# A change to a kernel

A Trainium2 kernel in raw Bass for eight cores. Each change is traced through the code before it is run; then its result is given, and at the end why.

## The inputs

From the reference program:

~~~python
D_MODEL = 1024
BATCH = 8
SEQ = 2048
DEPTH = 1
DEC_BATCH = 128
DEC_SEQ = 1
PAST_LEN = 16384
PAGE_SIZE = 128
PLE_DIM = 256
MIX_WIDTH = D_MODEL
GLA_HEADS = 4
GLA_WIDTH = MIX_WIDTH // 2
GLA_DV = GLA_WIDTH // GLA_HEADS
GLA_DK = GLA_DV // 2
GLA_RANK = 16
GLA_GATE_NORM = 16.0
GLA_CHUNK = 64
CONV_WIDTH = MIX_WIDTH - GLA_WIDTH
CONV_GROUPS = 8
CONV_K = 3
D_FF = ((8 * D_MODEL // 3 + 127) // 128) * 128
EPS = 1e-6
N_NORMS = 8
SPLIT_SIZES = (GLA_HEADS * GLA_DK, GLA_HEADS * GLA_DK, GLA_WIDTH, GLA_WIDTH, GLA_RANK, CONV_WIDTH, CONV_WIDTH, CONV_WIDTH)
IN_COLS = sum(SPLIT_SIZES)
kernel_name = "hymba_gla_shortconv_macaron_decoder_step"
def setup_inputs(seed: int = 0) -> dict:
    key = jax.random.key(seed)
    ks = jax.random.split(key, 24)
    nrm = lambda k, shape, scale: jax.random.normal(k, shape, jnp.float32) * scale
    D = D_MODEL
    return {
        "x_prompt": nrm(ks[0], (BATCH, SEQ, D), 1.0),
        "x_sample": nrm(ks[1], (DEC_BATCH, DEC_SEQ, D), 1.0),
        "state_gla": nrm(ks[2], (DEPTH, DEC_BATCH, GLA_HEADS, GLA_DK, GLA_DV), 1.0),
        "state_conv": nrm(ks[3], (DEPTH, DEC_BATCH, CONV_K - 1, CONV_WIDTH), 1.0),
        "p_prompt": nrm(ks[4], (DEPTH, BATCH, SEQ, PLE_DIM), 1.0),
        "p_sample": nrm(ks[5], (DEPTH, DEC_BATCH, DEC_SEQ, PLE_DIM), 1.0),
        "norm_g": 1.0 + nrm(ks[6], (DEPTH, N_NORMS, D), 0.05),
        "w_in": nrm(ks[7], (DEPTH, D, IN_COLS), D ** -0.5),
        "w_gate_up": nrm(ks[8], (DEPTH, GLA_RANK, GLA_HEADS * GLA_DK), GLA_RANK ** -0.5),
        "b_gate": nrm(ks[9], (DEPTH, GLA_HEADS * GLA_DK), 0.1),
        "gla_norm_g": 1.0 + nrm(ks[10], (DEPTH, GLA_DV), 0.05),
        "conv_w": nrm(ks[11], (DEPTH, CONV_K, CONV_WIDTH), CONV_K ** -0.5),
        "w_out": nrm(ks[12], (DEPTH, MIX_WIDTH, D), MIX_WIDTH ** -0.5),
        "ffn1_gate": nrm(ks[13], (DEPTH, D, D_FF), D ** -0.5),
        "ffn1_up": nrm(ks[14], (DEPTH, D, D_FF), D ** -0.5),
        "ffn1_down": nrm(ks[15], (DEPTH, D_FF, D), D_FF ** -0.5),
        "ffn2_gate": nrm(ks[16], (DEPTH, D, D_FF), D ** -0.5),
        "ffn2_up": nrm(ks[17], (DEPTH, D, D_FF), D ** -0.5),
        "ffn2_down": nrm(ks[18], (DEPTH, D_FF, D), D_FF ** -0.5),
        "w_ple_proj": nrm(ks[19], (DEPTH, PLE_DIM, D), PLE_DIM ** -0.5),
        "w_ple_gate": nrm(ks[20], (DEPTH, D, D), D ** -0.5),
    }
~~~

## The kernel

This version passes the check below. Parts that the changes do not touch are left out, as marked.

~~~python
import contextlib
import numpy as np
import concourse.bass as bass
import concourse.mybir as mybir
from concourse.bass_utils import run_bass_kernel_spmd
F32 = mybir.dt.float32
F32R = mybir.dt.float32r
AF = mybir.ActivationFunctionType
ALU = mybir.AluOpType
NCORES = 8
D = 1024
SEQ = 2048
NS = 16
DFF = 2816
NJ = DFF // 128
# ... lines 16 to 18 left out
TILES = [344] * 6
AHEAD = 6.0
RUN = 20.0
URGE = 2.0
# ... lines 23 to 28 stand in the diff
C_W = 392
C_OD, C_OV, C_UN, C_LN, C_NI = 0, 128, 256, 384, 512
CR_W = 640
class Ref:
# ... lines 33 to 35 left out
class Buf:
    def __init__(self, name, t, P, W):
        self.name, self.t, self.P, self.W = name, t, P, W
    def v(self, lo, hi, p0=0, p1=None, r=False, a=None, sl=None):
        p1 = self.P if p1 is None else p1
        ap = self.t[p0:p1, lo:hi]
        if r:
            ap = ap.bitcast(F32R)
        if a is not None:
            ap = ap.rearrange("p (a b) -> p a b", a=a)
            if sl is not None:
                ap = ap[:, :, sl[0]:sl[1]]
        return Ref(self.name, lo, hi, ap)
class Op:
    __slots__ = ("eng", "fn", "reads", "writes", "kw", "before", "after", "prio", "due")
    def __init__(self, eng, fn, reads, writes, kw, prio):
        self.eng, self.fn, self.reads, self.writes, self.kw, self.prio = eng, fn, reads, writes, kw, prio
        self.before, self.after, self.due = set(), [], None
class Prog:
    def __init__(self, nc, stack):
        self.nc, self.stack = nc, stack
        self.streams = {e: [] for e in ("pe", "act", "dve", "pool", "sp")}
# ... lines 58 to 60 left out
        self.known = {e: {} for e in self.streams}
        self.recs = {}
        self.out_tokens = []
        self.psum_names = set()
        self.done = {}
        self.free = {e: 0.0 for e in self.streams}
        self.link = 0.0
# ... lines 68 to 73 stand in the diff
    def psum(self, name):
        t = self.stack.enter_context(self.nc.psum_tensor("ps_" + name, [128, 512], F32))
        self.psum_names.add(name)
        return Buf(name, t, 128, 512)
    def _deps_read(self, r, deps, eng):
        ps = r.base in self.psum_names
        for rec in self.recs.get(r.base, []):
            if ps or (rec[0] < r.hi and r.lo < rec[1]):
                if rec[2] is not None:
                    deps.add(rec[2])
                if ps:
                    for k_, v_ in rec[3].items():
                        if not (k_[0] == "e" and k_[1] == eng):
                            deps.add((k_[0], k_[1], v_))
    def _deps_write(self, w, deps):
        ps = w.base in self.psum_names
        for rec in self.recs.get(w.base, []):
            if ps or (rec[0] < w.hi and w.lo < rec[1]):
                if rec[2] is not None:
# ... lines 93 to 95 left out
    def _split(self, base, lo, hi):
        out = []
        for rec in self.recs.setdefault(base, []):
            cuts = [rec[0]] + [x for x in (lo, hi) if rec[0] < x < rec[1]] + [rec[1]]
            for p, q in zip(cuts[:-1], cuts[1:]):
                out.append([p, q, rec[2], dict(rec[3])])
        self.recs[base] = out
        return out
    def _reg_read(self, r, tok):
        k_ = (tok[0], tok[1])
        at = r.lo
        for rec in sorted(self._split(r.base, r.lo, r.hi), key=lambda x: x[0]):
            if rec[0] < r.hi and r.lo < rec[1]:
                rec[3][k_] = max(rec[3].get(k_, 0), tok[2])
                if rec[0] > at:
                    self.recs[r.base].append([at, rec[0], None, {k_: tok[2]}])
                at = max(at, rec[1])
        if at < r.hi:
            self.recs[r.base].append([at, r.hi, None, {k_: tok[2]}])
    def _reg_write(self, w, tok):
        lst = [rec for rec in self._split(w.base, w.lo, w.hi) if not (w.lo <= rec[0] and rec[1] <= w.hi)]
        lst.append([w.lo, w.hi, tok, {}])
        self.recs[w.base] = lst
    def ready(self, eng, reads, writes):
        deps = set()
        for r in reads:
            self._deps_read(r, deps, eng)
        for w in writes:
            self._deps_write(w, deps)
        return max([self.done.get(d, 0.0) for d in deps if not (d[0] == "e" and d[1] == eng == "pe")] + [0.0]) + 0.1
# ... lines 126 to 135 left out
    def blocked(self, reads, writes):
        return any(self.clash(reads, writes, o) for o in self.pending)
    def op(self, eng, fn, reads=(), writes=(), **kw):
        reads, writes = list(reads), list(writes)
        if eng in ("pe", "pool"):
            self.settle([o for o in self.pending if self.clash(reads, writes, o)])
            return self.emit_op(eng, fn, reads, writes, **kw)
        new = Op(eng, fn, reads, writes, kw, self.prio)
        for o in self.pending:
            if self.clash(reads, writes, o):
                new.before.add(o)
                o.after.append(new)
        self.pending.append(new)
# ... lines 149 to 153 left out
    def emit_pending(self, o):
# ... lines 155 to 157 left out
        self.emit_op(o.eng, o.fn, o.reads, o.writes, **o.kw)
    def pick(self):
        best = None
        for o in self.pending:
            if o.before:
                continue
            if o.due is None:
                o.due = self.ready(o.eng, o.reads, o.writes)
            t = max(o.due, self.free[o.eng])
            tab = o.kw.get("table")
            turn = SWITCH if tab is not None and tab != self.table else 0.0
            key = (t + turn if o.due > self.free[o.eng] + 0.15 else self.free[o.eng], o.due - o.prio + turn)
            if best is None or key < best[0]:
# ... lines 171 to 176 stand in the diff
        for w in writes:
            self._deps_write(w, deps)
        if dma is None:
            self.seq[eng] += 1
            tok = ("e", eng, self.seq[eng])
# ... lines 182 to 187 left out
        start = max([self.free[eng]] + [self.done.get(d, 0.0) + 0.1 for d in deps if not (d[0] == "e" and d[1] == eng == "pe")])
        width = writes[0].hi - writes[0].lo if writes else 512
        if dma is None:
            if dur is None:
                dur = 0.19 + 0.00094 * min(width, 1376)
            if table is not None and table != self.table:
                dur += 1.28
                self.table = table
            self.free[eng] = start + dur
            self.done[tok] = start + dur
        else:
            self.free[eng] = start + (0.53 if eng == "pool" else 0.06)
            if eng == "pool":
# ... lines 201 to 205 left out
        for d in deps:
            key = (d[0], d[1])
            if d[0] == "e" and d[1] == eng and eng == "pe":
                continue
            if self.known[eng].get(key, 0) >= d[2]:
                continue
            need[key] = max(need.get(key, 0), d[2])
        for key, val in need.items():
            self.known[eng][key] = val
        self.streams[eng].append((sorted(need.items()), fn, tok, ndma))
# ... lines 216 to 219 left out
        if is_output:
            self.out_tokens.append(tok)
        return tok
    def finish_waits(self, eng="sp"):
        need = {}
        for d in self.out_tokens:
            key = (d[0], d[1])
            need[key] = max(need.get(key, 0), d[2])
        self.streams[eng].append((sorted(need.items()), None, None, 0))
    def emit(self, block):
# ... lines 230 to 232 left out
        def run(engname, e):
            for waits, fn, tok, ndma in prog.streams[engname]:
                for key, val in waits:
                    e.wait_ge(sem(key), val)
                if fn is None:
                    continue
                res = fn(e)
                if tok[0] == "e":
                    ins = res[-1] if isinstance(res, (list, tuple)) else res
                    ins.then_inc(prog.esem[tok[1]], 1)
                else:
                    lst = res if isinstance(res, (list, tuple)) else [res]
                    assert len(lst) == ndma
                    for ins in lst:
                        ins.then_inc(prog.dsem[tok[1]], 16)
        @block.tensor
        def _(e):
            run("pe", e)
        @block.scalar
        def _(e):
            run("act", e)
        @block.vector
        def _(e):
            run("dve", e)
        @block.gpsimd
        def _(e):
            run("pool", e)
        @block.sync
        def _(e):
            run("sp", e)
class Tile:
    def __init__(self, idx, t0, n, ns):
# ... lines 265 to 268 left out
        while lo < self.npr:
            hi = min(self.npr, lo + 128)
            self.chunks.append((lo, hi))
            lo = hi
        o = {}
        o["om"] = 0
# ... lines 275 to 284 left out
class Stream:
    def __init__(self, name, h, xn, W, rs, rq, sq, sb):
        self.name, self.h, self.xn, self.W, self.rs, self.rq, self.sq, self.sb = name, h, xn, W, rs, rq, sq, sb
        self.wi = 0
# ... lines 289 to 293 left out
        self.rel = 0
        self.nsq = 0
        self.work = 0.0
        self.end = 0.0
# ... lines 298 to 303 stand in the diff
        return nc.dram_tensor(name, list(shape), F32, kind="ExternalInput").ap()
    def dout(name, shape):
        return nc.dram_tensor(name, list(shape), F32, kind="ExternalOutput").ap()
    x_d = din("x", (D, NTOK))
# ... lines 308 to 311 left out
    csr_d = din("csr", (128, CR_W))
# ... lines 313 to 317 left out
    fA_d = [din(f"f{f}a", (NJ * 128, 2048)) for f in (1, 2)]
# ... lines 319 to 323 left out
    wg_d = din("wg", (2 * 128, 2048))
    wo_d = din("wo", (4 * 128, 2048))
    wpp_d = din("wpp", (4 * 128, 512))
    wpg_d = din("wpg", (4 * 128, 2048))
# ... lines 328 to 334 left out
    for i, n in enumerate(TILES):
        tiles.append(Tile(i, t0, n, NS if i == len(TILES) - 1 else 0))
# ... lines 337 to 340 left out
    with contextlib.ExitStack() as stack:
        P = Prog(nc, stack)
        cst = P.sbuf("cst", 128, C_W)
        csr = P.sbuf("csr", 128, CR_W)
# ... lines 345 to 359 left out
        banks = [P.psum(f"bank{i}") for i in range(8)]
        streams = []
        for i, nm in enumerate("AB"):
            streams.append(Stream(nm, P.sbuf("h" + nm, 128, 8 * NMAX), P.sbuf("xn" + nm, 128, 8 * NMAX),
                                  P.sbuf("W" + nm, 128, WMAX), P.sbuf("rs" + nm, 128, NMAX), P.sbuf("rq" + nm, 128, NMAX),
                                  P.sbuf("sq" + nm, 128, max(4 * NMAX, 1024)), banks[i]))
        for s_ in streams:
            s_.rT = P.sbuf("rT" + s_.name, 128, 4)
            s_.tg = [P.sbuf("tg%d" % i + s_.name, 128, NMAX) for i in range(2)]
            s_.uc = ucxs[streams.index(s_)]
# ... lines 370 to 378 left out
        held = set()
        cur = [streams[0]]
        last = {}
        def nb(hold=False):
            b = min((b_ for b_ in banks[2:] if b_.name not in held),
                    key=lambda b_: (P.blocked([], [b_.v(0, 512)]), P.ready("pe", [], [b_.v(0, 512)]), last.get(b_.name, 0)))
            rot["bank"] += 1
            last[b.name] = rot["bank"]
            if hold:
                held.add(b.name)
            return b
        def hold():
            while 6 - len(held) < 2:
                yield None
            return nb(True)
        def drop(b):
            held.discard(b.name)
# ... lines 396 to 399 left out
        def dma_in(eng, name, dst, src):
            P.op(eng, lambda e: e.dma_start(out=dst.ap, in_=src), writes=[dst], dma=name)
        def dma_out(name, dst_ap, src):
            P.op("sp", lambda e: e.dma_start(out=dst_ap, in_=src.ap), reads=[src], dma=name, is_output=True)
        def mms(groups, cover, extra=()):
            def fn(e):
                for out, pairs, first, last in groups:
                    n_ = len(pairs)
                    for i, (a, b) in enumerate(pairs):
                        ins = e.matmul(out.ap, a.ap, b.ap, start=(first and i == 0), stop=(last and i == n_ - 1))
                return ins
# ... lines 411 to 413 left out
                    rd += [a, b]
            us = sum(max(0.06 if a.ap.shape[-1] <= 16 else 0.111, (g[0].hi - g[0].lo) * 0.456e-3) for g in groups for a, b in g[1])
            P.op("pe", fn, reads=rd, writes=[cover], dur=us)
# ... lines 417 to 422 stand in the diff
                    ins = e.transpose(out.ap, in_.ap, idn.ap)
                return ins
            rd = []
            for _, i, d in items:
                rd += [i, d]
            P.op("pe", fn, reads=rd, writes=[cover], dur=0.25 * len(items))
        def act(out, in_, func, bias=None, scale=None):
            kw, rd = {}, [in_]
            for k, v in (("bias", bias), ("scale", scale)):
                if v is not None:
                    kw[k] = v.ap if isinstance(v, Ref) else v
                    if isinstance(v, Ref):
                        rd.append(v)
            table = "silu" if func in (AF.Silu, AF.Tanh) else "ln" if func in (AF.Ln, AF.Exp) else None
            P.op("act", lambda e: e.activation(out=out.ap, in_=in_.ap, func=func, **kw), reads=rd, writes=[out], table=table)
        def tt(out, in0, in1, op, eng="dve"):
            P.op(eng, lambda e: e.tensor_tensor(out=out.ap, in0=in0.ap, in1=in1.ap, op=op), reads=[in0, in1], writes=[out])
# ... lines 440 to 444 left out
        def ts(out, in0, s1, s2, op0, op1):
            rd = [in0] + ([s1] if isinstance(s1, Ref) else [])
            sc = s1.ap if isinstance(s1, Ref) else s1
            if op1 is None:
# ... lines 449 to 451 left out
        def cp(out, in_, eng="dve"):
            if eng == "act":
                act(out, in_, AF.Copy)
            else:
                P.op(eng, lambda e: e.tensor_copy(out=out.ap, in_=in_.ap), reads=[in_], writes=[out])
        def memset(ref, val=0.0, eng="dve"):
            P.op(eng, lambda e: e.memset(ref.ap, val), writes=[ref])
        ident = lambda k=128: cst.v(C_ID, C_ID + k, 0, k)
        eps1 = cst.v(C_EPS, C_EPS + 1)
# ... lines 461 to 463 left out
        def halves(d, blk):
            return [(d, blk, 0, 1024), (d, blk, 1024, 2048)]
        def ffn_w(f):
            o = []
            for j in range(NJ):
                o += [(fA_d[f], j, 1024, 2048), (fA_d[f], j, 0, 1024)]
            return o + [(fB_d[f], mh, 0, 1408) for mh in range(16)]
        def mix_w(smp):
            o = halves(wg_d, 0) + halves(wg_d, 1)
# ... lines 473 to 480 left out
            for m2 in range(4):
                o += halves(wo_d, m2)
            return o
        def ple_w():
            o = []
            for m2 in range(4):
                o += halves(wpg_d, m2) + [(wpp_d, m2, 0, 512)]
# ... lines 488 to 493 left out
        wst = {"issued": 0, "pos": 0}
        def pump(limit=None):
            freed = min(s.rel for s in streams)
            while wst["issued"] < len(order):
                i = wst["issued"]
                if i - freed >= NWS or (limit is not None and i >= limit):
                    return
                d, blk, w0, w1 = order[i]
                words = w1 - w0
                lo = wst["pos"]
                if lo + words > RW:
                    lo = 0
                if any(place[k][0] < lo + words and lo < place[k][1] for k in range(freed, i)):
                    return
                place.append((lo, lo + words))
                wst["pos"] = lo + words
                wst["issued"] += 1
                dst = WR.v(lo, lo + words, r=True)
                src = d[blk * 128:(blk + 1) * 128, w0:w1]
                P.op("pool", (lambda o, s: lambda e: e.dma_start(out=o.ap, in_=s))(dst, src), reads=gate0 if i == 2 else (), writes=[dst],
                     dma=f"ws{i % NWS}")
        def get(S, d, blk, w0=0):
            i = S.wi
            assert order[i][0] is d and order[i][1] == blk and order[i][2] == w0, (i, blk)
            while True:
                pump()
                if i < wst["issued"]:
                    break
                yield None
            S.wi += 1
            base, top = place[i]
            w = lambda lo, hi: WR.v(base + lo, base + hi, r=True)
            w.all = WR.v(base, top)
            return w
        def release(S):
            S.rel = S.wi if S.pin is None else min(S.wi, S.pin)
            pump()
        def later(fn, prio=0.0):
            keep, P.prio = P.prio, P.prio + prio
            fn()
# ... lines 534 to 538 left out
        def xv(S, c, n, r=True):
            return S.W.v((10 + c) * n, (11 + c) * n, r=r) if S.far else S.xn.v(c * n, (c + 1) * n, r=r)
        def raw(S, c, n, w=1, r=True):
# ... lines 542 to 550 left out
        def wv_(S, T, name, lo, hi, p0=0, p1=128, r=True, **kw):
            return S.W.v(T.o[name] + lo, T.o[name] + hi, p0, p1, r=r, **kw)
# ... lines 553 to 556 left out
        def pe(reads, writes=(), hot=False):
            return (list(reads), list(writes), hot)
# ... lines 559 to 561 left out
        def nsq(S, n, pair=False):
# ... lines 563 to 569 left out
        def stat(S, q, n, first, last):
            mm(S.sb.v(0, n), [(csr.v(C_OD, C_OD + 128, r=True), q)], first, last)
        def rsq(S, n, dst, eps):
            t = ta().v(0, n)
            P.prio = URGE
            act(t, S.sb.v(0, n), AF.Ln, bias=eps)
            act(dst.v(0, n), t, AF.Exp, scale=-0.5)
            P.prio = 0.0
        def flush(S, n, pend, seen, total, keep=0):
            while len(pend) > keep:
# ... lines 580 to 586 stand in the diff
                flush(S, n, pend, seen, total)
            rsq(S, n, S.rq, eps)
            nxt, cnt = [], [0]
            def add_pair(c):
                u = raw(S, c, n, 2)
                un = raw(S, c, n, 2, r=False)
                hp = S.h.v(c * n, (c + 2) * n)
                tt(two(u, n), two(un, n), both(S.rq.v(0, n), n), ALU.mult)
                tt(hp, hp, un, ALU.add)
            for c in range(0, 8, 2):
# ... lines 597 to 602 stand in the diff
                q = nsq(S, n, True)
                act(q, hp, AF.Square)
                for k in range(2):
                    act(xv(S, c + k, n), hv(S, c + k, n), AF.Identity, scale=gvec(gpre, c + k))
                nxt += [half_of(q, n, 0), half_of(q, n, 1)]
# ... lines 608 to 616 stand in the diff
                flush(S, n, pend, seen, total)
            return q
        def evac(S, T, m, bank, g, half, pend, seen, total):
            n = T.n
            at = lambda k: S.sq.v(k * n, (k + 1) * n)
            q = slot(S, (0, 1, 1, 2, 2, 3, 3, 0)[m], n, pend, seen, total)
# ... lines 623 to 627 left out
            if m == 3:
                tt(S.sq.v(0, n, r=True), at(0), at(1), ALU.add)
                pend.append(S.sq.v(0, n, r=True))
            if m == 5:
                pend.append(S.sq.v(2 * n, 3 * n, r=True))
            if m > 5:
                pend.append(q)
        def unit(S, w, n, lo, bank, hold=True):
            yield pe([xall(S, n), w.all], [bank.v(0, n)])
            mm(bank.v(0, n), [(w(lo + k * 128, lo + (k + 1) * 128), xv(S, k, n)) for k in range(8)])
# ... lines 638 to 640 left out
        def ffn(S, T, f, gpost, gnext, fetch=None, early=None):
            n = T.n
            hid = lambda j: hid_slot(S, j, n)
            enter_stage(S, n, 16 * NJ + 176)
            for j in range(NJ):
                if early is not None and j >= 8 and j < 16:
                    early(S, T, j - 8)
# ... lines 648 to 661 stand in the diff
                    act(t, t, AF.Silu)
                    drop(bg_)
                def gated(j=j, bu_=bu_, t=t):
                    tt(hid(j), bu_.v(0, n), t, ALU.mult)
                    drop(bu_)
                later(gate)
                later(gated)
            pend, seen = [], [0]
            for m in range(8):
                bk = yield from hold()
                for half in range(2):
                    w = yield from get(S, fB_d[f], 2 * m + half)
                    yield pe([hid(half * 11 + kk) for kk in range(11)] + [w.all] + (pend if half else []), [bk.v(0, n)])
                    if half:
                        flush(S, n, pend, seen, 5)
                    mm(bk.v(0, n), [(w(kk * 128, (kk + 1) * 128), hid(half * 11 + kk)) for kk in range(11)],
                       first=(half == 0), last=(half == 1))
                    release(S)
                def out(m=m, bk=bk):
                    evac(S, T, m, bk, gpost, True, pend, seen, 5)
                    drop(bk)
                    if m == 4:
                        t = ta().v(0, n)
                        act(t, S.rs.v(0, n), AF.Ln)
                        q = slot(S, 1, n, pend, seen, 5)
                        act(q, t, AF.Exp, scale=-2.0, bias=lneps)
                        pend.append(q)
# ... lines 689 to 695 stand in the diff
        def conv_unit(S, T, c, k):
            n = T.n
            if k == 0:
                while T.idx > 0 and not conv_done[T.idx - 1][c]:
                    yield None
            d, w0 = ((wca_d, 0), (wca_d, 1024), (wcb_d, 0))[k]
            w = yield from get(S, d, c, w0)
            b_ = yield from hold()
            yield from unit(S, w, n, 0, b_)
            release(S)
            u = S.uc
            if k == 0:
                tt(u.v(2, 2 + n), b_.v(0, n), S.rq.v(0, n), ALU.mult)
            elif k == 1:
                tt(u.v(2, 2 + n), b_.v(0, n), u.v(2, 2 + n), ALU.mult)
            else:
                conv_tail(S, T, c, b_)
            drop(b_)
# ... lines 714 to 716 left out
        def conv_tail(S, T, c, bb):
            n, npr = T.n, T.npr
            u = S.uc
            w0, w1, w2 = (sm.v(1 + c * 3 + j, 2 + c * 3 + j) for j in range(3))
            y1, y2 = tb(), tb()
            cp(u.v(0, 2), carry.v(c * 2, c * 2 + 2), "act")
            act(y1.v(0, npr), u.v(0, npr), AF.Identity, scale=w0)
# ... lines 724 to 726 left out
            if T.ns:
                c0 = scb.v(c * 2 * NS, c * 2 * NS + NS)
                c1 = scb.v(c * 2 * NS + NS, (c + 1) * 2 * NS)
                us = u.v(2 + npr, 2 + n)
                act(y1.v(npr, n), c0, AF.Identity, scale=w0)
                stt(y2.v(npr, n), c1, w1, y1.v(npr, n), ALU.mult, ALU.add)
                stt(y1.v(npr, n), us, w2, y2.v(npr, n), ALU.mult, ALU.add)
                cp(cso.v(c * 2 * NS, c * 2 * NS + NS), c1)
                cp(cso.v(c * 2 * NS + NS, (c + 1) * 2 * NS), us)
            tt(y1.v(0, n), y1.v(0, n), S.rs.v(0, n), ALU.mult)
            tt(wv_(S, T, "om", (4 + c) * n, (5 + c) * n), bb.v(0, n), y1.v(0, n), ALU.mult)
            conv_done[T.idx][c] = True
        def gla_norm(bo, w, osq_ref, eng="act"):
            bq = nb()
            mm(bq.v(0, w), [(csr.v(C_OV, C_OV + 128, r=True), osq_ref)])
            tl = ta().v(0, w)
            act(tl, bq.v(0, w), AF.Ln, bias=eps1)
# ... lines 744 to 748 left out
        def mixer(S, T):
# ... lines 750 to 758 left out
            bk = yield from hold()
            yield pe([xall(S, n)], [bk.v(0, n)])
            mm(bk.v(0, n, 0, 16), [(wrs.v(c * 16, (c + 1) * 16, r=True), xv(S, c, n)) for c in range(8)])
            tt(W.v(o["kz"], o["kz"] + n, 0, 16, r=True), bk.v(0, n, 0, 16), S.rs.v(0, n, 0, 16), ALU.mult)
# ... lines 763 to 772 stand in the diff
                    act(wv_(S, T, "om", i * n, (i + 1) * n), t, AF.Silu)
                    drop(bk)
                later(out)
            bt = yield from hold()
# ... lines 777 to 783 left out
            for k, (lo, hi, smp) in enumerate(secs):
                c = hi - lo
                bk = nb()
                mm(bk.v(0, 256, 0, c), [(W.v(o["kz"] + lo, o["kz"] + hi, 0, 16, r=True), wgu.v(0, 256, r=True))])
# ... lines 788 to 794 left out
                sps.append(mk)
# ... lines 796 to 800 left out
            E2 = wv_(S, T, "E", 0, 2 * n, r=False)
            I2 = wv_(S, T, "Einv", 0, 2 * n, r=False)
            I2r = wv_(S, T, "Einv", 0, 2 * n)
            for pp in range(2):
                bk = nb()
                groups = []
                for k, (lo, hi, smp) in enumerate(secs):
                    c = hi - lo
                    col = C_NI if smp else C_UN
                    groups.append((bk.v(lo, hi), [(sps[k](pp * 128, (pp + 1) * 128, c), csr.v(col, col + c, 0, c, r=True))], True, True))
                mms(groups, bk.v(0, n))
                act(wv_(S, T, "Einv", pp * n, (pp + 1) * n), bk.v(0, n), AF.Exp, scale=-1.0)
                act(wv_(S, T, "E", pp * n, (pp + 1) * n), bk.v(0, n), AF.Exp)
            yield from conv_chunk(S, T, 1)
            tt(two(I2r, n), two(I2, n), both(S.rs.v(0, n), n), ALU.mult)
            for pp in range(2):
                w = yield from get(S, wkq_d, 0, pp * 1024)
                bk = yield from hold()
                yield from unit(S, w, n, 0, bk)
                release(S)
                tt(wv_(S, T, "kt", pp * n, pp * n + npr), bk.v(0, npr), wv_(S, T, "Einv", pp * n, pp * n + npr, r=False), ALU.mult)
                if ns:
                    tt(wv_(S, T, "kt", pp * n + npr, (pp + 1) * n), bk.v(npr, n), S.rs.v(npr, n), ALU.mult)
                drop(bk)
            tt(two(I2r, n), two(E2, n), both(S.rs.v(0, n), n), ALU.mult)
            for pp in range(2):
                w = yield from get(S, wkq_d, 1, pp * 1024)
                bk = yield from hold()
                yield from unit(S, w, n, 0, bk)
                release(S)
                for hh in range(2):
                    hd, p0 = 2 * pp + hh, hh * 64
                    stt(wv_(S, T, "qtz", hd * n, hd * n + npr, p0, p0 + 64), bk.v(0, npr, p0, p0 + 64), 0.125,
                        wv_(S, T, "Einv", pp * n, pp * n + npr, p0, p0 + 64, r=False), ALU.mult, ALU.mult)
                    if ns:
                        stt(wv_(S, T, "qtz", hd * n + npr, (hd + 1) * n, p0, p0 + 64), bk.v(npr, n, p0, p0 + 64), 0.125,
                            S.rs.v(npr, n, p0, p0 + 64), ALU.mult, ALU.mult)
                drop(bk)
            def vrow(k, lo_, hi_, c):
                if secs[k][2]:
                    return vts.v(lo_, hi_, 0, c, r=True)
                return wv_(S, T, "vt", k * 512 + lo_, k * 512 + hi_, 0, c)
            for h2 in range(2):
                w = yield from get(S, wv_d, h2)
                for k, (lo, hi, smp) in enumerate(secs):
                    c = hi - lo
                    bk = yield from hold()
                    yield pe([w.all], [bk.v(0, 256)])
                    mm(bk.v(0, 256, 0, c), [(S.xn.v(kk * n + lo, kk * n + hi, r=True), w(kk * 256, (kk + 1) * 256)) for kk in range(8)])
                    if k == len(secs) - 1:
                        release(S)
# ... lines 852 to 855 left out
            def kz_build(lo, hi):
                c = hi - lo
                bt = nb()
                transposes([(bt.v(pp * 128, (pp + 1) * 128, 0, c), wv_(S, T, "kt", pp * n + lo, pp * n + hi, r=False), ident()) for pp in range(2)],
# ... lines 860 to 864 left out
            def step_a(s):
                lo, hi = T.chunks[s]
                c = hi - lo
                ba = nb()
                mms([(ba.v(hd * 128, hd * 128 + c, 0, c), [(wv_(S, T, "kt", (hd // 2) * n + lo, (hd // 2) * n + hi),
# ... lines 870 to 879 left out
            def step_c(s, am):
# ... lines 881 to 884 left out
                bo, bu = nb(True), nb()
                mms([(bo.v(hd * 128, hd * 128 + c), [(Sr[k % 2].v((hd // 2) * 128, (hd // 2 + 1) * 128, r=True),
                                                     wv_(S, T, "qtz", hd * n + lo, hd * n + hi)),
# ... lines 888 to 903 left out
            def step_d(s, bo, oq):
                lo, hi = T.chunks[s]
                c = hi - lo
                bq = nb()
                mm(bq.v(0, 4 * c), [(csr.v(C_OV, C_OV + 128, r=True), oq.v(512, 512 + 4 * c, r=True))])
                tl = ta().v(0, 4 * c)
                act(tl, bq.v(0, 4 * c), AF.Ln, bias=eps1)
# ... lines 911 to 926 left out
            if last_pass:
                for c in range(2, 4):
                    yield from conv_chunk(S, T, c)
                if ns:
                    S.pin = S.wi
                sgs = []
                for k in range(4):
                    w = yield from get(S, sg_d, 0, k * 1024)
                    sgs.append(w)
                    release(S)
# ... lines 937 to 939 left out
            def piece():
                for v in sg:
                    if v == "unit":
# ... lines 943 to 945 left out
            if ns:
                go = True
                for _ in range(2 * NS):
# ... lines 949 to 951 left out
            for s in range(nch):
                lo, hi = T.chunks[s]
                yield pe([wv_(S, T, "kt", 0, 2 * n), wv_(S, T, "qtz", 0, 4 * n)])
                am = step_a(s)
                if prev is not None:
# ... lines 957 to 968 left out
            if T.idx == len(tiles) - 1:
                dma_out("o_glap", glap_d.rearrange("a p v -> p a v"), Sst.v(0, 256, a=2))
                bk = nb()
# ... lines 972 to 975 left out
                for j in range(2):
                    bk = nb()
                    transposes([(bk.v(c * 128, (c + 1) * 128, 0, NS), cso.v(c * 2 * NS + j * NS, c * 2 * NS + (j + 1) * NS), ident()) for c in range(4)],
                               bk.v(0, 512))
                    t = tb()
# ... lines 981 to 999 stand in the diff
            kz_build(npr, n)
            kept = S.sq.v(0, 512, 0, NS, r=True)
            act(kept, W.v(o["kz"], o["kz"] + 512, 0, NS), AF.Copy)
# ... lines 1003 to 1018 left out
            for g in range(ng):
                yield "unit"
# ... lines 1021 to 1023 left out
                for pp in range(2):
                    sg, sn = decay(g, pp)
                    bk = yield from hold()
                    base = (g % 2) * 1024
                    prs = []
                    for hh in range(2):
                        hd = 2 * pp + hh
                        rv = S.xn.t[0:NS, base:base + 512 * G].bitcast(F32R).rearrange("p (a b) -> p a b", a=G)[:, :, hd * 128:(hd + 1) * 128]
                        prs.append((S.sq.v(pp * 256 + hh * 128, pp * 256 + (hh + 1) * 128, 0, NS, r=True),
                                    Ref(S.xn.name, base, base + 512 * G, rv)))
                    yield pe([S.xn.v(base, base + 512 * G)], [bk.v(0, 256)])
                    mm(bk.v(0, 256), prs)
                    tt(sg, sn, bk.v(0, 256), ALU.add)
                    drop(bk)
                    new.append((sg, sn))
                yield "unit"
                for pp in range(2):
# ... lines 1041 to 1043 left out
                    for b in range(G):
# ... lines 1045 to 1048 left out
                        groups.append((bo.v(col, col + 2), [(WR.v(sg.lo + b * 128, sg.lo + (b + 1) * 128, r=True), q2)], True, True))
# ... lines 1050 to 1054 left out
            yield "unit"
            yield pe([oq])
            t2 = gla_norm(bo, 64, oq)
            for hd in range(4):
                pp, hh = hd // 2, hd % 2
                src = t2.t[:, 0:64].rearrange("p (a b c) -> p a b c", a=2, b=NS)[:, pp, :, hh]
                P.op("dve", (lambda a_, b_, c_: lambda e: e.tensor_tensor(out=a_, in0=b_, in1=c_, op=ALU.mult))(
                    W.t[:, hd * n + npr:(hd + 1) * n].bitcast(F32R), W.t[:, hd * n + npr:(hd + 1) * n], src),
                    reads=[W.v(hd * n + npr, (hd + 1) * n), t2.v(0, 64)], writes=[W.v(hd * n + npr, (hd + 1) * n)])
        def load_p(S, T):
            for k2 in range(2):
                dma_in("pool", "pin%d%s" % (k2, S.name), wv_(S, T, "p", k2 * T.n, (k2 + 1) * T.n), p_d[k2 * 128:(k2 + 1) * 128, T.t0:T.t0 + T.n])
# ... lines 1067 to 1070 left out
        def load_x(S, T):
            for c in range(8):
                dst = S.W.v((10 + c) * T.n, (11 + c) * T.n, r=True)
                dma_in("pool", "xin%d%s" % (c, S.name), dst, x_src(T, c))
# ... lines 1075 to 1080 stand in the diff
                tt(q, hv(S, c, n), hv(S, c, n), ALU.mult)
                nxt.append(q)
# ... lines 1083 to 1091 stand in the diff
            flush(S, n, pend, seen, 8)
            rsq(S, n, S.rq, eps4)
            for c in range(8):
                def leave(c=c):
                    om = S.W.v(c * n, (c + 1) * n)
                    stt(S.W.v(c * n, (c + 1) * n, r=True), om, gvec(7, c), S.rq.v(0, n), ALU.mult, ALU.mult)
                    tt(hv(S, c, n), hv(S, c, n), om, ALU.add)
                    dma_out("oy%d%s" % (c, S.name), y_d[c * 128:(c + 1) * 128, T.t0:T.t0 + n], hv(S, c, n))
                later(leave, LEAVE)
        def ple(S, T, N):
            n = T.n
            enter_stage(S, n, 80)
            pend, seen = [], [0]
            bx, xq, xseen = None, [], [0]
            if N is not None:
                bx = yield from hold()
            def xsum(keep):
                while len(xq) > keep:
                    mm(bx.v(0, n), [(csr.v(C_OD, C_OD + 128, r=True), xq.pop(0))], xseen[0] == 0, xseen[0] == 7)
                    xseen[0] += 1
            def xprep(c):
                xr = S.W.v((10 + c) * n, (11 + c) * n)
                q = S.W.v((18 + c % 4) * n, (19 + c % 4) * n, r=True)
                act(q, xr, AF.Square)
                ts(S.W.v((10 + c) * n, (11 + c) * n, r=True), xr, gvec(0, c), None, ALU.mult, None)
                xq.append(q)
            for m in range(8):
# ... lines 1119 to 1131 stand in the diff
                    xprep(m)
                yield pe([wp_.all, wv_(S, T, "p", 0, 2 * n)], [bp_.v(0, n)])
                mm(bp_.v(0, n), [(wp_((q * 2 + k) * 128, (q * 2 + k + 1) * 128), wv_(S, T, "p", k * n, (k + 1) * n)) for k in range(2)])
                if q == 1:
                    release(S)
                t = tgate(S, n)
                def gate(bg_=bg_, t=t):
                    tt(t, bg_.v(0, n), S.rs.v(0, n), ALU.mult)
                    act(t, t, AF.Tanh, scale=0.5)
                    drop(bg_)
                def out(m=m, bp_=bp_, t=t):
                    omr = lambda r: S.W.v(m * n, (m + 1) * n, r=r)
                    stt(omr(True), t, 1.0, bp_.v(0, n), ALU.add, ALU.mult)
                    drop(bp_)
                    flush(S, n, pend, seen, 8, 3)
                    sqr = nsq(S, n)
                    act(sqr, omr(False), AF.Square)
                    pend.append(sqr)
                later(gate)
                later(out)
            if N is None:
                yield from turn(S, T, pend, seen)
# ... lines 1154 to 1158 left out
            act(t, bx.v(0, n), AF.Ln, bias=eps1)
# ... lines 1160 to 1163 left out
            S.tail = lambda: turn(S, T, pend, seen)
        def stream_prog(S, mine):
            yield from enter(S, mine[0])
            for k, T in enumerate(mine):
# ... lines 1168 to 1170 left out
                def fetch(T=T, N=N):
                    load_p(S, T)
                    if N is not None:
# ... lines 1174 to 1177 left out
        for c in range(8):
            load_h(streams[0], tiles[0], c)
        dma_in("sp", "c_cst", cst.v(0, C_W), cst_d[:, :])
        dma_in("pool", "c_csr", csr.v(0, CR_W, r=True), csr_d[:, :])
        pump(2)
        for c in range(8):
            load_h(streams[1], tiles[1], c)
        gate0 = [streams[1].h.v(0, 8 * tiles[1].n)]
        memset(Sst.v(0, 256))
# ... lines 1187 to 1192 stand in the diff
        def step(k):
            cur[0] = streams[k]
            P.prio = 0.0
            try:
                asks[k] = next(progs[k])
            except StopIteration:
                alive[k] = False
                asks[k] = None
                streams[k].rel = len(order)
                pump()
        steps = 0
        while any(alive) or P.pending:
            for k in range(2):
                if alive[k] and asks[k] is None:
                    step(k)
            now = P.free["pe"]
            soon = P.pick()
            if soon is not None and soon[1] <= now + LOOK:
# ... lines 1211 to 1213 left out
            for k in range(2):
                if not alive[k] or asks[k] is None:
                    continue
                rd, wr, hot = asks[k]
                if P.blocked(rd, wr):
                    continue
                r = P.ready("pe", rd, wr)
                if r <= now:
                    lead = streams[0].work - streams[1].work
                    if streams[0].stage != streams[1].stage:
                        want = k == 1
                    else:
                        want = (k == 0) == (lead < AHEAD or streams[0].end - streams[0].work < RUN)
# ... lines 1227 to 1229 left out
                if best is None or rank < best[0]:
                    best = (rank, k)
            if soon is not None and (best is None or (best[0][0] == 1 and soon[1] <= best[0][1])):
                P.emit_pending(soon[2])
                continue
            if best is None:
                steps += 1
                assert steps < 100000, "both streams wait"
                continue
            step(best[1])
            if steps == 0 and streams[0].wi == 1:
                steps = 1
                dma_in("sp", "c_sm", sm.v(0, 16), sm_d[:, :])
                dma_in("sp", "c_bg", bgb.v(0, 256), bg_d[:, :])
                dma_in("sp", "c_sc", scb.v(0, 4 * 2 * NS), sc_d[:, :])
                dma_in("pool", "c_wgu", wgu.v(0, 256, r=True), wgu_d[:, :])
                dma_in("pool", "c_wr", wrs.v(0, 128, r=True), wr_d[:, :])
        assert all(s.wi == len(order) for s in streams)
# ... lines 1248 to 1253 left out
def _prep_shared(inp):
# ... lines 1255 to 1257 left out
    csr = np.zeros((128, CR_W), f32)
    cst[:, C_ID:C_ID + 128] = np.eye(128)
    csr[:, C_OD:C_OD + 128] = 1.0 / D
    csr[:, C_OV:C_OV + 128] = 1.0 / 128
    tri = np.triu(np.ones((128, 128)))
    csr[:, C_UN:C_UN + 128] = tri * (-1.0 / 16)
    csr[:, C_LN:C_LN + 128] = (1.0 - tri) * (-1.0 / 16)
    cst[:, C_MK:C_MK + 128] = tri
    csr[:, C_NI:C_NI + 128] = np.eye(128) * (-1.0 / 16)
# ... lines 1267 to 1271 left out
    sh["csr"] = csr
# ... lines 1273 to 1307 left out
def kernel(**inputs):
# ... lines 1309 to 1311 left out
    for c in range(NCORES):
# ... lines 1313 to 1319 left out
        in_maps.append(m)
# ... lines 1321 to 1332 left out
~~~

## The check

Each version is built for the chip and then run in the instruction-level simulator with its race detector on. The run must end, and the outputs must be finite and agree with the reference within bounds. A version can fail by a data race, a semaphore race, a deadlock, NaN or inf, wrong values, a read of memory that it has not written, or a refusal by the build. The simulator fills memory that was never written with NaN and refuses most reads of bytes that still belong to an earlier tile.

## Change 1, to the kernel above

~~~diff
--- before.py
+++ after.py
@@ -23,6 +23,7 @@
 LOOK = 0.4
 LEAVE = -20.0
 SWITCH = 4.0
+WARM = 0.6
 NWS = 20
 COMPUTE = ("pe", "act", "dve", "pool")
 C_ID, C_MK, C_ONE, C_EPS = 0, 128, 256, 384
@@ -68,6 +69,7 @@
         self.table = None
         self.pending = []
         self.prio = 0.0
+        self.warm = None
     def sbuf(self, name, P, W):
         t = self.stack.enter_context(self.nc.sbuf_tensor("sb_" + name, [P, W], F32))
         return Buf(name, t, P, W)
@@ -171,6 +173,12 @@
                 best = (key, t, o)
         return best
     def emit_op(self, eng, fn, reads=(), writes=(), dma=None, ndma=1, is_output=False, dur=None, table=None):
+        if eng == "pe" and self.warm is not None:
+            idle = self.ready("pe", reads, writes) - self.free["pe"]
+            if idle > WARM:
+                fill, self.warm = self.warm, None
+                fill(WARM * idle)
+                self.warm = fill
         deps = set()
         for r in reads:
             self._deps_read(r, deps, eng)
@@ -298,6 +306,7 @@
         self.stage = 0
         self.far = False
         self.tail = None
+        self.lead = []
 def build_program():
     nc = bass.Bass("TRN2", target_bir_lowering=False)
     def din(name, shape):
@@ -417,6 +426,19 @@
             cur[0].work += us
         def mm(out, pairs, first=True, last=True):
             mms([(out, pairs, first, last)], out)
+        def warm(us):
+            k = int(us / 0.157)
+            free = [b_ for b_ in banks[2:] if b_.name not in held and not P.blocked([], [b_.v(0, 512)])
+                    and P.ready("pe", [], [b_.v(0, 512)]) <= P.free["pe"] + 0.1]
+            a, b = csr.v(C_OD, C_OD + 128, r=True), csr.v(0, 344, r=True)
+            if k < 1 or not free or P.ready("pe", [b], []) > P.free["pe"] + 0.1:
+                return
+            out = free[0].v(0, 344)
+            def fn(e):
+                for _ in range(k):
+                    ins = e.matmul(out.ap, a.ap, b.ap, start=True, stop=True)
+                return ins
+            P.emit_op("pe", fn, [a, b], [out], dur=0.157 * k)
         def transposes(items, cover):
             def fn(e):
                 for out, in_, idn in items:
@@ -580,7 +602,32 @@
                 q = pend.pop(0)
                 stat(S, q, n, seen[0] == 0, seen[0] == total - 1)
                 seen[0] += 1
-        def boundary(S, T, pend, seen, total, gpre, eps):
+        def begin(S, n, specs):
+            out = []
+            for d, blk, w0 in specs:
+                pump()
+                if S.wi >= wst["issued"] or 6 - len(held) < 3:
+                    break
+                w = yield from get(S, d, blk, w0)
+                out.append((w, nb(True)))
+            S.lead = [b for w, b in out]
+            return out
+        def feed(S, n, units, c0, c1):
+            if units:
+                yield pe([xv(S, c, n) for c in range(c0, c1)] + [w.all for w, b in units], [b.v(0, n) for w, b in units], True)
+                for w, b in units:
+                    mm(b.v(0, n), [(w(k * 128, (k + 1) * 128), xv(S, k, n)) for k in range(c0, c1)], c0 == 0, c1 == 8)
+            if c1 == 8:
+                release(S)
+        def prod(S, n, d, blk, w0):
+            if S.lead:
+                return S.lead.pop(0)
+            w = yield from get(S, d, blk, w0)
+            b = yield from hold()
+            yield from unit(S, w, n, 0, b)
+            release(S)
+            return b
+        def boundary(S, T, pend, seen, total, gpre, eps, specs):
             n = T.n
             if pend:
                 yield pe(pend, [S.sb.v(0, n)], True)
@@ -597,6 +644,7 @@
                 P.prio = URGE + 8 - c
                 add_pair(c)
             S.far = False
+            units = yield from begin(S, n, specs)
             for c in range(0, 8, 2):
                 P.prio = URGE + 8 - c
                 hp = S.h.v(c * n, (c + 2) * n)
@@ -608,9 +656,11 @@
                 if c >= 2:
                     yield pe(nxt[0:2], [S.sb.v(0, n)], True)
                     flush(S, n, nxt, cnt, 8, 2)
+                    yield from feed(S, n, units, c - 2, c)
             yield pe(nxt, [S.sb.v(0, S.sb.W)], True)
             flush(S, n, nxt, cnt, 8)
             rsq(S, n, S.rs, eps1)
+            yield from feed(S, n, units, 6, 8)
         def slot(S, k, n, pend, seen, total):
             q = S.sq.v(k * n, (k + 1) * n, r=True)
             if any(p.lo == q.lo for p in pend):
@@ -648,14 +698,8 @@
                 if j == 1 and S.tail is not None:
                     yield from S.tail()
                     S.tail = None
-                w = yield from get(S, fA_d[f], j, 1024)
-                bu_ = yield from hold()
-                yield from unit(S, w, n, 0, bu_)
-                release(S)
-                w = yield from get(S, fA_d[f], j, 0)
-                bg_ = yield from hold()
-                yield from unit(S, w, n, 0, bg_)
-                release(S)
+                bu_ = yield from prod(S, n, fA_d[f], j, 1024)
+                bg_ = yield from prod(S, n, fA_d[f], j, 0)
                 t = tgate(S, n)
                 def gate(bg_=bg_, t=t):
                     tt(t, bg_.v(0, n), S.rs.v(0, n), ALU.mult)
@@ -689,7 +733,7 @@
                 later(out)
             if fetch is not None:
                 fetch()
-            yield from boundary(S, T, pend, seen, 5, gnext, 0.0)
+            yield from boundary(S, T, pend, seen, 5, gnext, 0.0, [((wg_d, wpg_d)[f], 0, 0), ((wg_d, wpg_d)[f], 0, 1024)])
         gla_done = [False] * len(tiles)
         conv_done = [[False] * 4 for _ in tiles]
         gk = {"k": 0}
@@ -763,10 +807,7 @@
             drop(bk)
             tt(S.rq.v(0, n), S.rs.v(0, n), S.rs.v(0, n), ALU.mult)
             for i in range(4):
-                w = yield from get(S, wg_d, i // 2, (i % 2) * 1024)
-                bk = yield from hold()
-                yield from unit(S, w, n, 0, bk)
-                release(S)
+                bk = yield from prod(S, n, wg_d, i // 2, (i % 2) * 1024)
                 def out(i=i, bk=bk):
                     t = tgate(S, n)
                     tt(t, bk.v(0, n), S.rs.v(0, n), ALU.mult)
@@ -981,19 +1022,34 @@
                     cp(t.v(0, 512, 0, NS), bk.v(0, 512, 0, NS), "act")
                     dma_out("o_convs%d" % j, convs_d[:, j * 512:(j + 1) * 512], t.v(0, 512, 0, NS))
             pend, seen = [], [0]
-            ks = [4, 5, 6, 7, 0, 1, 2, 3]
+            early = []
+            for m in range(2):
+                pump()
+                if S.wi >= wst["issued"] or 6 - len(held) < 3:
+                    break
+                w = yield from get(S, wo_d, 0, m * 1024)
+                bk = nb(True)
+                yield pe([W.v(4 * n, 8 * n), w.all], [bk.v(0, n)])
+                mm(bk.v(0, n), [(w(k * 128, (k + 1) * 128), wv_(S, T, "om", k * n, (k + 1) * n)) for k in range(4, 8)], True, False)
+                early.append((w, bk))
             for m in range(8):
-                w = yield from get(S, wo_d, m // 2, (m % 2) * 1024)
-                bk = yield from hold()
+                if m < len(early):
+                    w, bk = early[m]
+                    ks = range(4)
+                else:
+                    w = yield from get(S, wo_d, m // 2, (m % 2) * 1024)
+                    bk = yield from hold()
+                    ks = [4, 5, 6, 7, 0, 1, 2, 3]
                 yield pe([W.v(0, 8 * n), w.all], [bk.v(0, n)])
                 flush(S, n, pend, seen, 4, 1)
-                mm(bk.v(0, n), [(w(k * 128, (k + 1) * 128), wv_(S, T, "om", k * n, (k + 1) * n)) for k in ks])
-                release(S)
+                mm(bk.v(0, n), [(w(k * 128, (k + 1) * 128), wv_(S, T, "om", k * n, (k + 1) * n)) for k in ks], m >= len(early), True)
+                if m >= len(early) - 1:
+                    release(S)
                 def out(m=m, bk=bk):
                     evac(S, T, m, bk, 3, False, pend, seen, 4)
                     drop(bk)
                 later(out)
-            yield from boundary(S, T, pend, seen, 4, 4, eps1)
+            yield from boundary(S, T, pend, seen, 4, 4, eps1, [(fA_d[1], 0, 1024), (fA_d[1], 0, 0)])
         def sample_gla(S, T, sgs, kz_build):
             n, npr = T.n, T.npr
             W, o = S.W, T.o
@@ -1075,6 +1131,7 @@
         def enter(S, T):
             n = T.n
             nxt, cnt = [], [0]
+            units = yield from begin(S, n, [(fA_d[0], j, w0) for j in range(2) for w0 in (1024, 0)])
             for c in range(8):
                 act(xv(S, c, n), hv(S, c, n), AF.Identity, scale=gvec(0, c))
                 q = nsq(S, n)
@@ -1083,9 +1140,11 @@
                 if c >= 1:
                     yield pe([nxt[0]], [S.sb.v(0, S.sb.W)], True)
                     flush(S, T.n, nxt, cnt, 8, 1)
+                    yield from feed(S, n, units, c - 1, c)
             yield pe(nxt, [S.sb.v(0, S.sb.W)], True)
             flush(S, T.n, nxt, cnt, 8)
             rsq(S, T.n, S.rs, eps1)
+            yield from feed(S, n, units, 7, 8)
         def turn(S, T, pend, seen):
             n = T.n
             yield pe(pend, [S.sb.v(0, n)], True)
@@ -1119,13 +1178,19 @@
                 if m % 2 == 0:
                     ws = []
                     for q in range(2):
-                        w = yield from get(S, wpg_d, m // 2, q * 1024)
+                        w = None
+                        if m > 0 or q >= len(S.lead):
+                            w = yield from get(S, wpg_d, m // 2, q * 1024)
                         ws.append(w)
                     wp_ = yield from get(S, wpp_d, m // 2)
                 q = m % 2
-                bg_ = yield from hold()
-                bp_ = yield from hold()
-                yield from unit(S, ws[q], n, 0, bg_)
+                if S.lead:
+                    bg_ = S.lead.pop(0)
+                    bp_ = yield from hold()
+                else:
+                    bg_ = yield from hold()
+                    bp_ = yield from hold()
+                    yield from unit(S, ws[q], n, 0, bg_)
                 flush(S, n, pend, seen, 8, 2)
                 if N is not None:
                     xsum(2)
@@ -1187,6 +1252,7 @@
         memset(Sr[0].v(0, 256))
         memset(carry.v(0, 8))
         ts(nglh.v(0, 64), ngl.v(0, 64), 0.5, 0.0, ALU.mult, ALU.add)
+        P.warm = warm
         progs = [stream_prog(streams[0], tiles[0::2]), stream_prog(streams[1], tiles[1::2])]
         asks = [None, None]
         alive = [True, True]
~~~

### Trace

1. The diff, hunk by hunk:
- A constant `WARM = 0.6` and a field `self.warm`.
- `emit_op` calls `fill(WARM * idle)` before a PE op when the modelled PE idle exceeds 0.6.
- `Stream` gains `self.lead = []`.
- A new `warm(us)` issues dummy matmuls from `csr` into an unheld bank of `banks[2:]`.
- New `begin`, `feed` and `prod`; `boundary` gains `specs`, holds up to two banks and feeds products pair by pair.
- `ffn` and the gate loop of `mixer` take banks through `prod`.
- Output projection: up to two `early` half-sums.
- `enter`: `begin` with four specs on `fA_d[0]`.
- `ple` pops `S.lead`.
- `P.warm = warm` after the first loads.

2. Warm filler, operand legality. `a` is `csr.v(0,128)` and `b` is `csr.v(0,344)`, both viewed as F32R, and the output is 344 fp32 columns, within one 512-column bank. All 640 `csr` words are written by `dma_in("pool", "c_csr", ...)`, and emission adds that token as a wait. The legality of these operands closes.

3. Can the filler overwrite live PSUM? It refuses held banks and banks that a pending op touches. Banks carried across yields (`bu_`, `bg_`, down-projection `bk`, `early`, units) are held. An unheld bank whose reader is not queued when another PE op is emitted would be exposed. The printed unheld uses, such as `gla_norm` and the Exp pair, queue the reader straight after the matmul. `step_c` takes `bu` with plain `nb()`, and its further lines are left out, so that place stays open. `self.warm = None` during the call stops recursion.

4. Accumulation in `feed`. For a boundary the calls are (0,2), (2,4), (4,6), (6,8): start only at `c0 == 0`, stop only at `c1 == 8`. In `enter` they are (0,1), ..., (6,7), (7,8). Each unit has its own bank, so no `first_mm` clears a neighbour's bits; the Trainium skill's PSUM page says such a clear covers the whole bank on the quadrants written. The two early sums do k = 4..7 with first, then k = 0..3 with `m >= len(early)` False, into their own banks. This closes.

5. Weight order and release. `ffn_w` lists (j,1024), (j,0), and `enter` asks (0,1024), (0,0), (1,1024), (1,0), which matches. `mix_w` starts with `halves(wg_d, 0)`, matching the specs of f = 0; `ple_w` starts with `halves(wpg_d, 0)`. Release comes at `c1 == 8`, after the last use. With two early blocks, m = 0 does not release and m = 1 does, with both finished by then. The `assert` in `get` holds.

6. Could bank holding starve both streams? `begin` allows a hold while at least 3 of 6 are free, so two boundaries may hold 2 + 2. If stream A then enters `ple` with a next tile, `bx` makes five held, and `bp_ = yield from hold()` sees 6 - 5 = 1 < 2. Stream B, leaving its own boundary for `ple`, would wait for `bx` likewise. That would reach `assert steps < 100000`. It needs A's final feed to fall while B's leads are held. `AHEAD = 6.0` with eight wide DVE ops in a boundary makes an overlap conceivable, but the modelled schedule decides, and several of its lines are left out. This is possible, not established.

7. The start of the program, traced by hand. Before the loop `pump(2)` issues two weight blocks. On the first trip `asks[0] is None`, so `step(0)` runs `stream_prog`, whose first line is `yield from enter(S, mine[0])`. `enter` now calls `begin` before any yield.
- Spec 0: `pump()` without a limit issues further blocks; held = 0, 6 free; `get` sets `S.wi = 1`.
- Spec 1: held = 1, 5 free; `S.wi = 2`.
- Spec 2: `wi` = 2; 4 free; `S.wi = 3`.
- Spec 3: 3 free, not below 3; `S.wi = 4`.

`get` does not yield, since `begin` checked `S.wi >= wst["issued"]` first. Does `pump()` reach four blocks? `i - freed >= NWS` is 3 - 0 against 20. The ring size `RW` is not printed, but the sample path keeps four 1024-word blocks in `sgs` under `S.pin`, so four fit. The `gate0` read of block 2 only adds a wait.

8. Who watches `S.wi`? The main loop, after `step(best[1])`, has `if steps == 0 and streams[0].wi == 1:`. This guard is unchanged. Under it stand the loads of `sm`, `bgb`, `scb`, `wgu` and `wrs`. In the old code `enter` took no weight, so the first `get` in `ffn` left `wi` at 1 at a yield, and the guard fired.

Now stream 0's count goes 0, 1, 2, 3, 4 inside one `step(0)`, which the loop reaches before its first test of the guard. Afterwards the count only grows. The equality is therefore never seen and the five loads are never emitted. No printed line loads these buffers elsewhere; the initial loads name `cst` and `csr` only.

9. Which read is met? `ffn` 1 reads weights, `xn` and statistics, not these buffers. In `mixer`, `mm(bk.v(0, n, 0, 16), [(wrs.v(...), xv(S, c, n)) ...])` reads `wrs`, which nothing has written. The dependency tracker finds no record for `wrs`, so it adds no wait and the builder does not object. Further on, `wgu`, `bgb` and the `sm` convolution weights are read in the same state. If the simulator let such reads through, NaN would flow through `kz` into the gates and the output.

10. The remaining places. In `mixer` the first `hold()` comes with two leads held; while the other stream holds two leads, 2 are free and it proceeds. In `ffn` leads are popped and dropped by `gate` and `gated`, so four leads from `enter` drain while stream B, with 2 free, takes no units. `ple` with one lead gets `ws[1]` when `q >= len(S.lead)`, in order.

11. Weighing. The missed equality rests on printed lines and holds on every schedule that fits four blocks. The hold starvation of step 6 would come earlier, in the build, but is only possible. The forecast is a read of never-written `wrs` in the first mixer, with NaN as its visible form if the simulator reports values instead.

Verdict before the run: it reads memory that it has not written, or goes out of bounds (chance of passing: 6 in 100).

### Result

The version read memory that it had not written, or went out of bounds.

~~~text
RuntimeError: Attempt to read data for sbuf tensor sb_wrs (id: 13) accessed memory that's uninitialized
~~~

## Trying a fix

Steps 7 to 9 found this fault: `sb_wrs` in the message is the never-loaded `wrs` (13 is only its id). A repair must make the guard accept the count of 4 that `begin` leaves; `steps` still limits it to one firing, which emits all five loads.

~~~diff
--- before.py
+++ after.py
@@ -1304,5 +1304,5 @@
                 continue
             step(best[1])
-            if steps == 0 and streams[0].wi == 1:
+            if steps == 0 and streams[0].wi >= 1:
                 steps = 1
                 dma_in("sp", "c_sm", sm.v(0, 16), sm_d[:, :])
~~~

The guard now holds after the first `step(best[1])`, with `wi` at 4, so `sm`, `bgb`, `scb`, `wgu` and `wrs` are loaded before any mixer op is traced, and the tracker adds waits. The early leads and the filler stay. The five loads shift the modelled schedule, so the bank starvation of step 6 could appear; a fault after the first mixer may have been hidden. The failing version did finish its build, which favours a pass. Chance of passing: 77 in 100.

The patched version passed the check.

The pass confirms that relaxing the guard cures the fault; the patched version was not run on a chip. No order is added beyond the five loads and their waits, and no part of the change is given up. The try's "must" is too strict: emitting the five loads before the loop, outside the guard, would also write these buffers before they are read. The "count of 4" rests on the unprinted `RW`, but `>= 1` does not need it. The bank starvation of step 6 did not strike, yet its rule in `begin` and `hold` stands unmended and is not proven safe.

## Why change 1 failed

A one-time action tied to an exact counter value happens only if the driving loop tests the counter while it has that value. The rule comes from the code and the message. Before the change `enter` took no weight, so stream 0 yielded in `ffn` with the count at 1. A chip would be harmed too: no instruction loads the five buffers there either.

The trace in hindsight. The forecast was right. Step 8 decided it, on the count of step 7, and step 9 named the buffer that the message reports.

One slip: step 8 says "the initial loads name `cst` and `csr` only". The printed opening also has `load_h` for both streams and `pump(2)`. `pump` writes only `WR`; the body of `load_h` is left out, but the message shows that `wrs` stayed unwritten, so the finding stands.

Step 7's claim that four blocks fit is inferred from `sgs`, since `RW` is not printed; any count of two or more would miss the equality. Step 3 left `step_c` open on left-out lines, and step 5 takes part of `mix_w` unseen.

The error is a data read in the run, so the build had finished: the starvation of step 6 and the assert in `get` did not strike in that schedule. The patched version keeps the same bank rule in `boundary`, `enter` and `ple`, and it passed.

To carry over. When a change lets a generator advance a counter several times before it yields, look for every equality test on that counter in the driving loop, and for the one-time loads that hang on it.
